# A change to a kernel

A Trainium2 kernel in Tile. Each change is traced through the code before it is run; then its result is given, and at the end why.

## The inputs

From the reference program:

~~~python
D_MODEL = 1024
BATCH = 1
SEQ = 256
DEPTH = 2
GRID_W = 64
CTX_LEN = 256
ROPE_BASE = 10000.0
N_MOD = 6
MLA_HEADS = 8
MLA_Q_RANK = 256
MLA_KV_RANK = 128
MLA_NOPE = 64
MLA_ROPE = 32
MLA_V = 64
MLA_SCALE = (MLA_NOPE + MLA_ROPE) ** -0.5
Q_BLOCK = 128
RET_HEADS = 8
RET_DK = 64
RET_DV = 64
RET_CHUNK = 128
DN_HEADS = 8
DN_DK = 128
DN_DV = 128
DN_CONV = 5
DN_CHUNK = 64
PEER_HEADS = 8
PEER_KEYS = 128
PEER_N = PEER_KEYS * PEER_KEYS
PEER_QDIM = 256
PEER_TOPK = 16
PEER_BLOCK = 128
DEEPNORM_ALPHA = (2 * DEPTH) ** 0.25
DEEPNORM_BETA = (8 * DEPTH) ** -0.25
N_EVEN = (DEPTH + 1) // 2
N_ODD = DEPTH // 2
AR_SIZES = (MLA_Q_RANK, MLA_KV_RANK, MLA_ROPE, RET_HEADS * RET_DK, RET_HEADS * RET_DK, RET_HEADS * RET_DV, RET_HEADS * RET_DV)
AR_IN = MLA_Q_RANK + MLA_KV_RANK + MLA_ROPE + 2 * RET_HEADS * RET_DK + 2 * RET_HEADS * RET_DV
AR_OUT = MLA_HEADS * MLA_V + RET_HEADS * RET_DV
DN_IN = 2 * DN_HEADS * DN_DK + 2 * DN_HEADS * DN_DV + 4 * DN_HEADS
~~~

The reference program's inputs, by name, type and shape:

~~~text
x: float32 [1, 256, 1024]
c: float32 [1, 1024]
ctx: float32 [1, 256, 1024]
c_ctx: float32 [1024]
ada_w: float32 [2, 1024, 6144]
ada_b: float32 [2, 6144]
ln1_g: float32 [2, 1024]
ln1_b: float32 [2, 1024]
ln2_g: float32 [2, 1024]
ln2_b: float32 [2, 1024]
ar_w_in: float32 [1, 1024, 2464]
mla_q_norm: float32 [1, 256]
mla_w_uq: float32 [1, 256, 768]
mla_kv_norm: float32 [1, 128]
mla_w_ukv: float32 [1, 128, 1024]
ret_gn_g: float32 [1, 512]
ar_w_out: float32 [1, 1024, 1024]
dn_w_in: float32 [1, 1024, 4128]
dn_conv: float32 [1, 5, 3072]
dn_a_log: float32 [1, 2, 8]
dn_dt_bias: float32 [1, 2, 8]
dn_norm_g: float32 [1, 128]
dn_w_out: float32 [1, 1024, 1024]
peer_w_q: float32 [2, 1024, 2048]
peer_k1: float32 [2, 8, 128, 128]
peer_k2: float32 [2, 8, 128, 128]
peer_u: float32 [2, 16384, 1024]
peer_v: float32 [2, 16384, 1024]
~~~

## The kernel

This version passes the check below. Parts that the changes do not touch are left out, as marked.

~~~python
import math
from contextlib import ExitStack
from itertools import chain, count, cycle
import numpy as np
import concourse.bass as bass
import concourse.tile as tile
from concourse import mybir
F32 = mybir.dt.float32
F32R = mybir.dt.float32r
F16 = mybir.dt.float16
I32 = mybir.dt.int32
U32 = mybir.dt.uint32
# ... lines 13 to 17 left out
P = 128
D = 1024
KD = D // P
T = 256
NTB = T // P
T2 = 2 * T
# ... lines 24 to 26 left out
NE = 128
# ... lines 28 to 31 left out
EARLY = 12, 24
# ... lines 33 to 35 left out
KLEAD = 14
STEPS = 0, 1, 1
ORDER = '30 32 20 22 24 26 34 00 02 36 04 06'
# ... lines 39 to 50 left out
def _consts():
# ... lines 52 to 100 left out
    c["own"] = (q[:, None] == np.arange(4)[None, :]).astype(np.float32)
# ... lines 102 to 104 left out
SMALL = {"ident": [P], "gt": [P], "le": [P], "lt": [P], "ge": [P], "own": [4], "par": [2], "nxt": [2, 4], "half": [2],
# ... lines 106 to 117 left out
def layout(i):
# ... lines 119 to 163 left out
    a["small"] = np.concatenate([a.pop(n).reshape(P, -1) for n in SMALL], 1)
    return a
def weave(*gens, until=None, steps=1):
    live = list(gens)
    while live:
        for g in list(live):
            if next(g, live) is live:
                live.remove(g)
        for _ in range(steps if until is not None else 0):
            next(until, None)
def pipe(gens, width, every=1):
    gens, live = list(gens), []
    for n in count():
        if not gens and not live:
            return
        if gens and len(live) < width and n % every == 0:
            live.append(gens.pop(0))
        for g in live[::-1]:
            if next(g, live) is live:
                live.remove(g)
            yield
# ... lines 185 to 187 left out
    def tile(self, *args, **kw):
        return next(self.pools).tile(*args, **kw)
# ... lines 190 to 193 left out
class Tags:
    def __init__(self, pool, **other):
        self.pool, self.other = pool, other
    def tile(self, shape, dtype, tag=None, **kw):
        pool, tag, bufs = self.other.get(tag, (self.pool, tag, kw.pop("bufs", None)))
        return pool.tile(shape, dtype, tag=tag, **{**kw, "bufs": bufs})
class Model:
# ... lines 201 to 204 left out
    def pool(self, es, name, bufs=1, space=None, side="left"):
        kw = {} if space is None else {"space": space}
        return es.enter_context(self.tc.tile_pool(name=name, bufs=bufs, side=side, reuse_waits="tile", **kw))
    def mm(self, out, l, r, start=True, stop=True):
        self.nc.tensor.matmul(out, l, r, start=start, stop=stop)
    def mm3(self, out, ls, rs, start, stop):
        m = self.mm
        m(out, ls[0], rs[0], start, False)
        m(out, ls[0], rs[1], False, False)
        m(out, ls[1], rs[0], False, stop)
    def split(self, pool, x, shape, tag, bufs=None, eng=None, hi_eng="act"):
# ... lines 216 to 230 left out
        self.c, at = {}, 0
# ... lines 232 to 252 left out
    def ada_first(self, pool, ps, xT):
# ... lines 254 to 257 left out
        for m in range(2):
            rows = pool.tile([2, D], F32, tag="adar", name=f"adar{m}", bufs=1)
            for h in range(2):
                g = 2 * m + h
                o = ps.tile([P, 512], F32, tag="ps", name=f"adap{g}")
                for k0 in range(0, KD, 4):
                    w = pool.tile([P, 4, 512], F32, tag="adaw", name=f"adaw{g}{k0}", bufs=3)
                    nc.sync.dma_start(w, self.a["ada_w"][g, :, k0:k0 + 4, :])
                    for k in range(4):
                        self.mm(o[:2, :], cc[:, k0 + k, :], w[:, k, :], k0 + k == 0, k0 + k == KD - 1)
                nc.scalar.copy(rows[:, h * 512:(h + 1) * 512], o[:2, :])
                nc.scalar.dma_start(xT[:, 2 * g:2 * g + 2, :], self.a["xT"][:, 2 * g:2 * g + 2, :])
            o = ps.tile([P, KD, 2], F32, tag="ps", name=f"adat{m}")
            for k in range(KD):
                self.mm(o[:, k, :], rows[:, k * P:(k + 1) * P], self.c["ident"][:2, :2])
# ... lines 273 to 294 left out
            o = ps.tile([P, 512], F32, tag="ps", name=f"adag{l}{m}{s}{h}")
# ... lines 296 to 299 left out
    def row_bcast(self, pool, out, col):
# ... lines 301 to 303 left out
        self.mm(out, g, self.c["ident"])
# ... lines 305 to 319 left out
    def norm_rows(self, pool, l, which, tag=None):
        rows = []
        for z in "gb":
            t = pool.tile([P, D], F32, name=f"l{z}{l}{which}", **({"tag": tag, "bufs": 2} if tag else {}))
            self.nc.gpsimd.dma_start(t, self.a[f"ln{which}_{z}"][l])
            rows.append(t)
        return rows
    def gates(self, pool, ps, l, which, streams):
        return {s: self.gate_row(pool, ps, l, 2 if which == 1 else 5, s) for s in streams}
    def norm(self, pool, x, ys, gate, z=None):
# ... lines 330 to 334 left out
        for h in range(2):
            sl = slice(h * 512, (h + 1) * 512)
            nc.vector.tensor_mul(t[:, sl], ys[h], gate[:, sl])
            if z is None:
# ... lines 339 to 344 left out
        rs = pool.tile([P, 2], F32, tag="lnrs", name=f"lnrs{n}", bufs=2)
        self.rstd(rs[:, :1], mv[:, 1:2], 1.0, "e5")
        nc.vector.scalar_tensor_tensor(rs[:, 1:], mv[:, 0:1], -1.0, rs[:, :1], ALU.mult, ALU.mult)
        nc.scalar.activation(x, t, AF.Identity, bias=rs[:, 1:], scale=rs[:, :1])
    def affine(self, eng, x, rows):
        eng.tensor_mul(x, x, rows[0])
        eng.tensor_add(x, x, rows[1])
    def modulate(self, pool, ps, l, m, x, s, hs, i0, ln):
        nc = self.nc
        sl = slice(i0 * P, (i0 + 2) * P)
# ... lines 355 to 362 left out
            o = ps.tile([P, 512], F32, tag="ps", name=f"xt{self.n}")
# ... lines 364 to 369 left out
    def norm_modulate(self, pool, ps, ln, mod, x, streams, ys, gates, hs, zs=None):
# ... lines 371 to 383 left out
    def mixer0(self, open_x, open_h):
        nc, a, c = self.nc, self.a, self.c
        es, eq, eh, ew, ep = (ExitStack() for _ in range(5))
        ps = self.pool(es, "m0ps", 8, PSUM, side="right")
        pcat = self.pool(es, "m0cat", 1, side="right")
        cat = [[pcat.tile([P, 4, T2], F32R, name=f"cat{n}{z}") for z in "hl"] for n in "ab"]
        def put(j, rows, x):
            hi, lo = cat[j // 4]
            nc.scalar.copy(hi[rows, j % 4, :], x)
            nc.vector.tensor_sub(lo[rows, j % 4, :], x, hi[rows, j % 4, :].bitcast(F32))
        pq = self.pool(eq, "m0q", 1)
        VM = pq.tile([P, 4, 512], F32, name="VM")
        rq = pq.tile([P, 4, T2], F32, name="rq")
        rk = pq.tile([P, 4, T2], F32, name="rk")
        rv = pq.tile([P, 4, 512], F32, name="rv")
        rg = pq.tile([P, 4, T2], F32, name="rg")
        kr = pq.tile([P, T2], F32, name="kr")
        ropeq = pq.tile([P, T2], F32, name="ropeq")
        cs = [pq.tile([P, 3, T2], F32R, name="cq" + z) for z in "hl"]
        ph = self.pool(eh, "m0h", 1)
        hh = ph.tile([P, KD, T2], F32R, name="h0h")
        hl = ph.tile([P, KD, T2], F32R, name="h0l")
# ... lines 406 to 412 left out
        with ExitStack() as e2:
            p = self.pool(e2, "m0ada", 1, side="right")
            xT = p.tile([P, KD, T2], F32, name="xT0")
            self.ada_first(p, ps, xT)
            ws = [weights(a["ar_in"][j], [P, KD, P], f"arw{j}") for j in range(3)]
            zs = [ps.tile([P, T2], F32, tag="ps", name=f"z{j}") for j in range(3)]
            for k in range(KD):
                for s in range(2):
                    sl = slice(s * T, (s + 1) * T)
# ... lines 422 to 429 left out
        ropek = p1.tile([P, T2], F32, name="ropek")
# ... lines 431 to 434 left out
        cq = p1.tile([P, 3, T2], F32, name="cq")
        def proj(j):
            ws = weights(a["ar_in"][j], [P, KD, P], f"arw{j}")
            o = ps.tile([P, T2], F32, tag="ps", name=f"z{j}")
# ... lines 439 to 441 left out
        def low():
            sqs = []
            for j in range(3):
                nc.scalar.copy(cq[:, j, :], zs[j])
                sq = p1.tile([P, T2], F32, tag="sq", name=f"sq{j}", bufs=3)
                nc.scalar.activation(sq, cq[:, j, :], AF.Square)
                sqs.append(sq)
            yield
            ss = ps.tile([P, 8], F32, tag="ps", name="cqss")
            for tb in range(4):
                sl = slice(tb * P, (tb + 1) * P)
                self.mm(ss[:, tb:tb + 1], sqs[0][:, sl], c["ones"][:, :1], True, False)
                self.mm(ss[:, tb:tb + 1], sqs[1][:, sl], c["ones"][:, :1], False, True)
                self.mm(ss[:, 4 + tb:5 + tb], sqs[2][:, sl], c["ones"][:, :1])
            v = p1.tile([P, 8], F32, name="cqv")
            nc.vector.tensor_scalar(v[:, :4], ss[:, :4], 1.0 / 256, 1e-6, ALU.mult, ALU.add)
            nc.vector.tensor_scalar(v[:, 4:], ss[:, 4:], 1.0 / 128, 1e-6, ALU.mult, ALU.add)
            r = p1.tile([P, 8], F32, name="cqr")
            nc.scalar.activation(r, v, AF.Sqrt)
            nc.vector.reciprocal(r, r)
            nc.vector.tensor_mul(v, v, r)
            nc.vector.tensor_mul(v, v, r)
            nc.vector.tensor_scalar(v, v, -0.5, 1.5, ALU.mult, ALU.add)
            nc.vector.tensor_mul(r, r, v)
            yield
            for b in range(2):
                o = ps.tile([P, T2], F32, tag="ps", name=f"cqb{b}")
                for tb in range(4):
                    self.row_bcast(p1, o[:, tb * P:(tb + 1) * P], r[:, b * 4 + tb:b * 4 + tb + 1])
                for i in ((0, 1), (2,))[b]:
                    g = qn[:, i:i + 1] if i < 2 else kvn
                    nc.vector.scalar_tensor_tensor(cq[:, i, :], cq[:, i, :], g, o, ALU.mult, ALU.mult)
                    nc.scalar.copy(cs[0][:, i, :], cq[:, i, :])
                    nc.vector.tensor_sub(cs[1][:, i, :], cq[:, i, :], cs[0][:, i, :].bitcast(F32))
            yield
            w = pw.tile([P, 512], F32, tag="w", name="uv", bufs=2)
            nc.sync.dma_start(w, a["uv"])
            ws = self.split(pw, w, [P, 512], "arw")
            yield
            for tb in range(4):
                o = ps.tile([P, 512], F32, tag="ps", name=f"vm{tb}")
                sl = slice(tb * P, (tb + 1) * P)
                self.mm3(o, (cs[0][:, 2, sl], cs[1][:, 2, sl]), ws, True, True)
                nc.scalar.copy(VM[:, tb, :], o)
        def key():
            o = proj(3)
            t1 = p1.tile([P, T2], F32, tag="sq", name="krt", bufs=3)
            nc.vector.tensor_mul(t1, o, ropek)
            t2 = p1.tile([P, T2], F32, tag="sq", name="krs", bufs=3)
            nc.scalar.copy(t2[64:P, :], t1[0:64, :])
            nc.vector.tensor_add(kr[64:P, :], t1[64:P, :], t2[64:P, :])
            yield
        def ret_proj(j):
            o = proj(j)
            if j >= 12:
                nc.scalar.activation(rg[:, j - 12, :], o, AF.Silu)
                yield
                return
            dst = (rq if j < 8 else rk)[:, (j - 4) % 4, :]
            nc.scalar.copy(dst, o)
            yield
            o = ps.tile([P, T], F32, tag="ps", name=f"zr{j}")
            self.mm(o, perm, dst[:, T:])
            t1 = p1.tile([P, T], F32, tag="rt", name=f"rt{j}", bufs=2)
            nc.vector.tensor_mul(t1, o, rsin)
            nc.vector.tensor_mul(dst[:, T:], dst[:, T:], rcos)
            nc.vector.tensor_add(dst[:, T:], dst[:, T:], t1)
        def ret_v():
            os = [ps.tile([P, 512], F32, tag="ps", name=f"rvp{tb}") for tb in range(4)]
            for k0 in range(0, KD, 2):
                ws = weights(a["ar_rv"][:, k0:k0 + 2, :], [P, 2, 512], f"rvw{k0}")
                for i in range(2):
                    k = k0 + i
                    for tb in range(4):
                        sl = slice(tb * P, (tb + 1) * P)
                        self.mm3(os[tb], (hh[:, k, sl], hl[:, k, sl]), (ws[0][:, i, :], ws[1][:, i, :]), k == 0, k == KD - 1)
                yield
            for tb in range(4):
                nc.scalar.copy(rv[:, tb, :], os[tb])
        with ExitStack() as e2:
            pa = self.pool(e2, "m0ada2", 1, side="right")
            self.silu_rows(pa)
            def units():
                for m in (2, 3, 4):
                    for k in range(KD):
                        self.ada_unit(pa, 0, m, k, (0, 1))
                        yield
            weave(low(), pipe([key()] + [ret_proj(j) for j in range(4, 16)], 2), units())
            weave(ret_v())
        ep.close()
        ew.close()
        eh.close()
        pr_ = self.pool(eq, "m0re", 3)
        blk = pr_.tile([P, P], F32, name="blk", bufs=1)
        nc.gpsimd.dma_start(blk, a["blk"])
# ... lines 537 to 542 stand in the diff
            nc.sync.dma_start(w[:, 2, :], a["uk"][:, h * P:(h + 1) * P])
            ws = self.split(p, w, [P, 3, P], "uqk")
            o = ps.tile([P, T2], F32, tag="ps", name=f"q{h}")
            for k in range(2):
                self.mm3(o, (ws[0][:, k, :], ws[1][:, k, :]), (cs[0][:, k, :], cs[1][:, k, :]), k == 0, k == 1)
            QT = p.tile([P, T2], F32, tag="QT", name=f"QT{h}")
            nc.vector.tensor_mul(QT, o, ropeq)
            o = ps.tile([P, T2], F32, tag="ps", name=f"k{h}")
            self.mm3(o, (ws[0][:, 2, :], ws[1][:, 2, :]), (cs[0][:, 2, :], cs[1][:, 2, :]), True, True)
            KT = p.tile([P, T2], F32, tag="KT", name=f"KT{h}")
            nc.scalar.copy(KT[0:64, :], o[0:64, :])
            nc.vector.tensor_copy(KT[64:P, :], kr[64:P, :])
            yield
            prs = []
            for s in range(2):
                nk = T * (s + 1)
                pr = p.tile([P, 2, nk], F32, tag=f"pr{s}", name=f"pr{s}{h}")
                mx = p.tile([P, 2], F32, tag="mx", name=f"mx{s}{h}", bufs=6)
                sm = p.tile([P, 2], F32, tag="sm", name=f"sm{s}{h}", bufs=6)
                os = []
                for qb in range(2):
                    q0 = s * T + qb * P
                    if s or not qb:
                        o = ps.tile([P, 512], F32, tag="ps", name=f"s{s}{h}{qb}")
                    o1 = o if s else o[:, qb * T:(qb + 1) * T]
                    self.mm(o1, QT[:, q0:q0 + P], KT[:, :nk])
                    os.append(o1)
                if s:
                    for qb in range(2):
                        nc.vector.reduce_max(mx[:, qb:qb + 1], os[qb], AX.X)
                else:
                    nc.vector.reduce_max(mx, o.rearrange("p (q k) -> p q k", q=2), AX.X)
                nc.vector.tensor_scalar_mul(mx, mx, -MLA_SCALE)
                for qb in range(2):
                    nc.scalar.activation(pr[:, qb, :], os[qb], AF.Exp, bias=mx[:, qb:qb + 1], scale=MLA_SCALE, accum_out=sm[:, qb:qb + 1])
                nc.vector.reciprocal(sm, sm)
                nc.vector.tensor_mul(pr, pr, sm.unsqueeze(2).broadcast_to([P, 2, nk]))
                prs.append(pr)
# ... lines 581 to 587 stand in the diff
                        for qb in range(2):
                            nc.tensor.transpose(o[:, i, qb * P:(qb + 1) * P], prs[s][:, qb, (kb + i) * P:(kb + i + 1) * P], c["ident"])
# ... lines 590 to 631 stand in the diff
            o = ps.tile([P, T2], F32, tag="ps", name=f"gm{hp}")
            self.mm(o, blk, of)
            nc.vector.tensor_sub(of, of, o)
            sq = p.tile([P, T2], F32, tag="gsq", name=f"gsq{hp}", bufs=2)
            nc.scalar.activation(sq, of, AF.Square)
            yield
            o = ps.tile([P, 8], F32, tag="ps", name=f"gv{hp}")
            for tb in range(4):
                self.mm(o[:, 2 * tb:2 * tb + 2], sq[:, tb * P:(tb + 1) * P], half)
            r = p.tile([P, 4, 2], F32, tag="gr", name=f"gr{hp}", bufs=2)
            self.rstd(r, o.rearrange("p (b z) -> p b z", z=2), 1.0 / 64, "e5")
            yield
            o = ps.tile([P, T2], F32, tag="ps", name=f"gb{hp}")
            for tb in range(4):
                g = p.tile([P, 2, 64], F32, tag="gbc", name=f"gbc{hp}{tb}")
                nc.vector.tensor_copy(g, r[:, tb, :].unsqueeze(2).broadcast_to([P, 2, 64]))
                self.mm(o[:, tb * P:(tb + 1) * P], g.rearrange("p z d -> p (z d)"), c["ident"])
# ... lines 649 to 655 stand in the diff
            p = self.pool(e2, "m0o", 1, side="right")
            w = []
            for k in range(KD):
                r = p.tile([P, D], F32, tag="woutr", name=f"woutr{k}", bufs=3)
                nc.sync.dma_start(r, a["ar_out"][:, k, :])
                w.append(self.split(p, r, [P, D], f"wout{k}", eng=nc.gpsimd if k % 3 == 2 else nc.vector))
                next(rest, None)
            weave(rest)
            eq.close()
            x = open_x()
            p = self.pool(e2, "m0n", 1, side="right")
            def y(tb):
                sl = slice(tb * P, (tb + 1) * P)
                ys = []
                for h in range(2):
                    hs = slice(h * 512, (h + 1) * 512)
                    o = ps.tile([P, 512], F32, tag="ps", name=f"y{tb}{h}")
                    for k in range(KD):
                        cc = cat[k // 4]
                        self.mm3(o, (cc[0][:, k % 4, sl], cc[1][:, k % 4, sl]), (w[k][0][:, hs], w[k][1][:, hs]), k == 0, k == KD - 1)
                    ys.append(o)
                return ys
            rows = self.gates(p, ps, 0, 1, (0, 1))
            h = open_h()
            self.norm_modulate(p, ps, (0, 1), (0, 3), x, (0, 1), y, rows, h)
        es.close()
        return x, h
    def query(self, l, j, u, pool, eng):
        w = pool.tile([P, KD, P], F32, tag="ur", name="wq" + u, bufs=2)
        self.nc.sync.dma_start(w, self.a["p_wq"][l, j])
        return self.split(pool, w, [P, KD, P], "us", bufs=BUFS[l], eng=eng)
    def route(self, l, hs, parts, ps, first, pd, early, rows=None):
        nc, a, c = self.nc, self.a, self.c
        nb = sum(len(tbs) for tbs in parts)
        spread_tbs = [tb for tbs in parts for tb in tbs if rows is None or tb != rows.tb]
        wd = self.dram.tile([len(spread_tbs) * P // WG, P, NE, WG], F32, name=f"W{l}")
        es = ExitStack()
        p = self.pool(es, "rt", 1, side="right")
        V = p.tile([P, nb, NH, 2, TOPK], F32, name=f"V{l}")
        I = p.tile([P, nb, NH, 2, TOPK], U32, name=f"I{l}")
        SC = p.tile([P, nb, NH, TOPK], F32, name=f"SC{l}")
        J = p.tile([P, nb, NH, TOPK], U32, name=f"J{l}")
        p = self.pool(es, "rtw", 2, side="right")
        eq_ = ExitStack()
        pq = self.pool(eq_, "rtq", 2)
        kT = pq.tile([P, 16, P], F32, name=f"kT{l}", bufs=1)
        nc.sync.dma_start(kT, a["p_k"][l])
        def top16(pool, vals, v, i, n, nm):
            w = pool.tile([P, n], F32, tag=f"tw{n}", name="tw" + nm, bufs=2)
            nc.vector.max(v[:, 0:8], vals)
            nc.vector.max_index(i[:, 0:8], v[:, 0:8], vals)
            nc.vector.match_replace(w, v[:, 0:8], vals, -3.0e38)
            nc.vector.max(v[:, 8:16], w)
            nc.vector.max_index(i[:, 8:16], v[:, 8:16], w)
        rects = ((0, 1, 16, 0), (1, 3, 8, 16), (4, 4, 4, 40), (8, 8, 1, 56))
        def project(part, j):
            tbs = parts[part]
            n, N = len(tbs), len(tbs) * P
            ts = slice(tbs[0] * P, tbs[0] * P + N)
            u = f"{l}{part}{j}"
            ws = first[j] if part == 0 and j < len(first) else self.query(l, j, u, pd, nc.gpsimd)
            o = ps.tile([P, 512], F32, tag="ps", name="pq" + u)
            for k in range(KD):
                self.mm3(o[:, :N], (ws[0][:, k, :], ws[1][:, k, :]), (hs[0][:, k, ts], hs[1][:, k, ts]), k == 0, k == KD - 1)
            q = pq.tile([P, N], F32, tag="q", name="pqs" + u)
            nc.scalar.copy(q, o[:, :N])
            yield
            o = ps.tile([P, 512], F32, tag="ps", name="sc" + u)
            for i in range(n):
                self.mm(o[:, i * P:(i + 1) * P], q[:, i * P:(i + 1) * P], kT[:, j, :])
            S = scores[part, j] = pq.tile([P, N], F32, tag="S", name="S" + u, bufs=SB)
            nc.scalar.copy(S, o[:, :N])
        def top(part, j):
            tbs = parts[part]
            n = len(tbs)
            t0 = slice(tbs[0], tbs[0] + n)
            u = f"{l}{part}{j}"
            S = scores.pop((part, j))
            h = j // 2
            for i, tb in enumerate(tbs):
# ... lines 736 to 738 left out
            if j % 2:
                cand = pq.tile([P, n, 64], F32, tag="cand", name="cand" + u)
                for r0, nr, nl, at in rects:
                    nc.vector.tensor_tensor(cand[:, :, at:at + nr * nl].rearrange("p b (r c) -> p b r c", r=nr), V[:, t0, h, 0, r0:r0 + nr].unsqueeze(3).broadcast_to([P, n, nr, nl]), V[:, t0, h, 1, :nl].unsqueeze(2).broadcast_to([P, n, nr, nl]), ALU.add)
# ... lines 743 to 745 left out
        def choose(part):
            pr = pipe([project(part, j) for j in range(16)], 2)
# ... lines 748 to 751 left out
            while True:
                ends = [next(g, pr) is pr for g in (pr, tp)]
# ... lines 754 to 759 left out
        def decode(part):
# ... lines 761 to 763 left out
            t0, u = slice(tbs[0], tbs[0] + n), f"{l}{part}"
# ... lines 765 to 790 left out
            If = p.tile([P, n, NH, 2, TOPK], F16, tag="If", bufs=min(2, len(parts)), name="If" + u)
# ... lines 792 to 811 left out
            tr = ps.tile([P, 512], F32, tag="ps", name="tr" + t)
# ... lines 813 to 820 left out
        def spread(tb, HA):
            t = f"{l}{tb}"
            for gi in range(P // OH):
# ... lines 824 to 838 left out
                for q4 in range(OH // 4):
                    o = ps.tile([P, 512], F32, tag="ps", name=f"wp{t}{gi}{q4}")
                    for i4 in range(4):
                        x = q4 * 4 + i4
                        for z in range(2):
                            self.mm(o[:, i4 * P:(i4 + 1) * P], O[:, 1, x, :], A[:, z, x, :], z == 0, z == 1)
# ... lines 845 to 850 left out
        for part, tbs in enumerate(parts):
# ... lines 852 to 862 left out
            for i, tb in enumerate(tbs):
                if i + 1 < len(tbs):
                    slots(tbs[i + 1])
                elif rows is not None:
                    rows.choose(gates[rows.tb][0], [place(rows.tb, n) for n in range(2)], hs, ps)
# ... lines 868 to 871 left out
    class Rows:
# ... lines 873 to 879 left out
        def choose(self, g, ii, hs, ps):
# ... lines 881 to 884 left out
            ts = slice(self.tb * P, (self.tb + 1) * P)
            for h in range(2):
                o = ps.tile([P, 512], F32, tag="ps", name=f"rowt{h}")
                for i in range(4):
                    for z in range(2):
                        self.m.mm(o[:, i * P:(i + 1) * P], hs[z][:, 4 * h + i, ts].bitcast(F32), c["ident"], z == 0, z == 1)
                nc.scalar.copy(self.h[:, h * 512:(h + 1) * 512], o)
        def steps(self, pool):
            m, nc = self.m, self.m.nc
            tabs = m.a["p_ur"], m.a["p_v"][0].rearrange("n p d -> (n p) d")
            rows = {}
            def gather(z, s):
                if 0 <= s < P:
                    t = rows[z, s] = pool.tile([P, D], F32, tag="row" + "uv"[z], name=f"row{'uv'[z]}{s}", bufs=RING[z])
# ... lines 899 to 901 left out
            for s in range(P + LAG):
                if s < P:
                    u = rows.pop((0, s))
# ... lines 905 to 909 left out
                if s % 4 == 1 and 5 <= s < P + 4:
                    q = slice(s - 5, s - 1)
                    nc.vector.tensor_mul(self.g[:, q], self.g[:, q], self.act[:, q])
                v = s - LAG
                if v >= 0:
                    nc.vector.scalar_tensor_tensor(self.y, rows.pop((1, v)), self.g[:, v:v + 1], self.y, ALU.mult, ALU.add)
                yield
    class Dense:
# ... lines 918 to 924 left out
        def act(self, c, ps, tag, early=True):
# ... lines 926 to 937 left out
        def run(self, wd, done, pool, psa, psv, fill, sums=None, ready=None):
# ... lines 939 to 942 left out
            def weighted(c):
# ... lines 944 to 950 left out
                g = self.g.pop(c)
# ... lines 952 to 957 left out
            def products(c0, group, tb):
                os = []
                for h in range(2):
                    sl, hl = slice(tb * P, (tb + 1) * P), slice(h * 512, (h + 1) * 512)
                    if sums is not None:
# ... lines 963 to 967 left out
                    for i, (gs, vs) in enumerate(group):
                        first = i == 0 and (sums is not None or c0 == 0)
                        last = i + 1 == len(group) and (sums is not None or c0 + i == NE - 1)
                        m.mm3(o, (gs[0][:, sl], gs[1][:, sl]), (vs[0][:, hl], vs[1][:, hl]), first, last)
                    os.append(o)
                return os
            todo = None
            for c0 in [*range(0, NE - 2 * G, G), NE - 2 * G]:
# ... lines 976 to 981 left out
                for c in range(c0, c0 + G if c0 < NE - 2 * G else NE):
                    group.append(weighted(c))
                for tb in range(nb if todo else 0):
                    os = products(*todo, tb)
                    for h in range(2 if sums is not None else 0):
                        s = sums[:, tb, h * 512:(h + 1) * 512]
                        if todo[0] == 0:
                            nc.vector.tensor_copy(s, os[h])
                        else:
                            nc.vector.tensor_add(s, s, os[h])
# ... lines 992 to 995 left out
    def deltanet(self, hs, next_h, open_x, ahead, xt):
# ... lines 997 to 999 left out
        ps, psr = self.pool(es, "m1ps", 5, PSUM, side=side), self.pool(es, "m1pr", 3, PSUM, side=side)
        both = Both(ps, psr, ps, ps, psr, ps, psr, ps)
# ... lines 1002 to 1007 left out
        kT = p.tile([P, NH, T2], F32, name="kT")
# ... lines 1009 to 1018 left out
        def gates(pw, pv):
# ... lines 1020 to 1026 left out
            o = ps.tile([P, 512], F32, tag="ps", name="abp")
# ... lines 1028 to 1032 left out
            o = ps.tile([P, 4, 32], F32, tag="ps", name="abt")
# ... lines 1034 to 1056 left out
            for n, (mf, mb) in (("negc", ("le", "ge")), ("sfx", ("gt", "lt")), ("tot", ("ones", "ones"))):
                o = ps.tile([P, 512], F32, tag="ps", name="ds" + n)
                ov = o[:, :64].rearrange("p (b u) -> p b u", b=4)
                for d, m in enumerate((mf, mb)):
                    self.mm(ov[:, :, d * 8:d * 8 + 8], c[m], sm["g"][:, :, d * 8:d * 8 + 8])
# ... lines 1062 to 1064 left out
        def heads(kind, h0, pool, bufs, ps):
# ... lines 1066 to 1068 left out
            N = T2 - t0
# ... lines 1070 to 1072 left out
            for i in range(2):
                j = kind * 8 + h0 + i
                ws = weights(a["dn_in"][j], f"{j}")
                o = ps.tile([P, 512], F32, tag="ps", name=f"dz{j}")
                step = T if kind == 1 and h0 < 4 else N
                for s in range(0, N, step):
                    sl = slice(t0 + s, t0 + s + step)
# ... lines 1080 to 1107 left out
                    o = ps.tile([P, 4, P], F32, tag="ps", name=f"dtr{n}{i}")
# ... lines 1109 to 1116 left out
            o = ps.tile([P, 512], F32, tag="ps", name="dss" + n)
            for i in range(2):
                for tb in range(nb):
                    self.mm(o[:, i * nb + tb:i * nb + tb + 1], sq[:, i, tb * P:(tb + 1) * P], c["ones"][:, :1])
# ... lines 1121 to 1125 left out
                o = ps.tile([P, 512], F32, tag="ps", name=f"qb{n}{i}")
# ... lines 1127 to 1133 left out
        def decay(pool, tg, h0, d, n, tag, bufs):
            mr, ml = (("le", "gt"), ("ge", "lt"))[d]
            u = slice(d * 8 + h0, d * 8 + h0 + 4)
            rg = pool.tile([P, 4, P], F32, tag="rg", name="rg" + n, bufs=2)
            (nc.vector if "r" in JP else nc.gpsimd).tensor_tensor(rg, c[mr].unsqueeze(1).broadcast_to([P, 4, P]), sm["g"][:, tg, u].unsqueeze(2).broadcast_to([P, 4, P]), ALU.mult)
            o = ps.tile([P, 512], F32, tag="ps", name="gd" + n)
            self.mm(o, c[ml], rg.rearrange("p u i -> p (u i)"))
# ... lines 1141 to 1148 left out
        def inv_rows(I, h0):
            while not known.issuperset(range(h0, h0 + 4)):
                yield
            for tg in range(4):
                tsl = slice(tg * P, (tg + 1) * P)
                es4 = [decay(pr, tg, h0, d, f"{tg}{h0}{d}", "E", 2)[0] for d in range(2)]
                yield
                kk = ps.tile([P, 4, P], F32, tag="ps", name=f"kk{tg}{h0}")
                for i in range(4):
                    self.mm(kk[:, i, :], kT[:, h0 + i, tsl], kT[:, h0 + i, tsl])
# ... lines 1159 to 1164 left out
                for b in range(4):
                    sl = slice(b * 32, b * 32 + 32)
# ... lines 1167 to 1189 left out
        def inv_join(I, h0, tg, d):
# ... lines 1191 to 1194 left out
            u = slice(u0, u0 + 4)
            n = f"{h0}{tg}{d}"
            def ji(b, w):
                j, i = slice(b, b + w), slice(b + w, b + 2 * w)
# ... lines 1199 to 1204 left out
            spread(X[:, tg, u, :], TX.unsqueeze(2).broadcast_to([P, 4, 4, 32]), c["own"], nc.gpsimd if "X" in JP else nc.vector)
# ... lines 1206 to 1209 left out
            o = ps.tile([P, 4, 32], F32, tag="ps", name="y" + n)
            for q in range(4):
                self.mm(o[:, q, :], O[:, q, :], TD[:, q, :])
            nc.scalar.copy(Y, o)
            yield
            o = ps.tile([P, 4, P], F32, tag="ps", name="x" + n)
            o2 = ps.tile([P, 4, 32], F32, tag="ps", name="t" + n)
            for q in range(4):
                self.mm(o2[:, q, :], X[:, tg, u0 + q, :], Y[:, q, :])
                self.mm(o[:32, q, :], Y[:, q, :], X[:, tg, u0 + q, :])
            for b in (0, 64):
                j, i = ji(b, 32)
                cc = slice(32, 64) if d else slice(0, 32)
# ... lines 1223 to 1227 left out
            o = ps.tile([P, 4, 64], F32, tag="ps", name="yy" + n)
            for q in range(4):
                self.mm(o[i, q, :], BT[j, q, i], TC[j, q, :])
            nc.scalar.copy(Y[i], o[i])
            yield
            o = ps.tile([P, 4, 64], F32, tag="ps", name="xx" + n)
            for q in range(4):
                self.mm(o[j, q, :], Y[i, q, :], X[i, tg, u0 + q, i])
            nc.scalar.mul(X[j, tg, u, i], o[j], -1.0)
        def joins(I, h0):
            return pipe([inv_join(I, h0, tg, d) for tg in range(4) for d in range(2)], 6)
# ... lines 1239 to 1241 left out
        for I, h0 in ((IA, 0), (IB, 4)):
            I.BT = pi.tile([P, 4, 8, P], F32, name=f"BT{h0}")
        IA.X = XA
        with ExitStack() as er:
            pr = self.pool(er, "dnr", 1, side=side)
            rest = after(KLEAD, pipe([heads(int(o[0]), int(o[1]), pv, 3, psr) for o in ORDER.split()], 3, 2))
            with ExitStack() as ek:
                pk = self.pool(ek, "dnk", 1)
                weave(pipe([heads(1, h0, pk, 4, both) for h0 in range(0, NH, 2)], 4, 2), gates(pk, pv), inv_rows(IA, 0), until=rest)
            weave(inv_rows(IB, 4), until=rest, steps=STEPS[0])
        pi = self.pool(ei, "dns", 1, side=side)
        for z, I in enumerate((IA, IB)):
            I.work = [pi.tile([P, 32, 32], F32, tag="sv", name=f"{n}{z}", bufs=6) for n in ("L", "Tt", "tm")]
        weave(inv_solve(IA, 0, nc.vector), until=rest, steps=STEPS[1])
        pj = self.pool(ei, "dnj", 1, side=side)
        weave(inv_solve(IB, 1, SOLVE(nc)), joins(IA, 0), until=rest, steps=STEPS[2])
        weave(rest)
        ew.close()
        ps = both
# ... lines 1261 to 1265 left out
        def queries(tb, h0):
            tg = 2 + tb
            es4 = []
            for d in range(2):
                n = f"q{tb}{h0}{d}"
                u = slice(d * 8 + h0, d * 8 + h0 + 4)
                E, rg = decay(px, tg, h0, d, n, "E", 3)
                es4.append(E)
                o = ps.tile([P, 512], F32, tag="ps", name="gr" + n)
                self.mm(o, c["ones"], rg.rearrange("p u i -> p (u i)"))
# ... lines 1276 to 1278 left out
            qk = ps.tile([P, 4, P], F32, tag="ps", name=f"qk{tb}{h0}")
            for i in range(4):
                self.mm(qk[:, i, :], kT[:, h0 + i, tg * P:(tg + 1) * P], qT[:, h0 + i, tb * P:(tb + 1) * P])
            for d in range(2):
                u = slice(d * 8 + h0, d * 8 + h0 + 4)
                nc.vector.tensor_mul(AT[:, tb, u, :], qk, es4[d])
            yield
        def recur(s, d, h0):
            for step in range(NTB):
                tb = step if d == 0 else NTB - 1 - step
                tg = 2 * s + tb
                tsl = slice(tg * P, (tg + 1) * P)
                u0 = d * 8 + h0
                u = slice(u0, u0 + 4)
                n = f"{s}{step}{d}{h0}"
                zero = s == 0 and step == 0
                last = s == 1 and step == NTB - 1
                if not last:
                    o = ps.tile([P, 4, P], F32, tag="ps", name="kt" + n)
# ... lines 1298 to 1305 left out
                else:
                    o = ps.tile([P, 4, P], F32, tag="ps", name="ks" + n)
                    for q in range(4):
                        self.mm(o[:, q, :], kT[:, h0 + q, tsl], S[:, u0 + q, :])
# ... lines 1310 to 1313 left out
                o = ps.tile([P, 4, P], F32, tag="ps", name="tr" + n)
                for q in range(4):
                    self.mm(o[:, q, :], (IB if h0 else IA).X[:, tg, d * 4 + q, :], R[:, q, :])
# ... lines 1317 to 1319 left out
                if not last:
                    so = ps.tile([P, 4, P], F32, tag="ps", name="s" + n)
                    for q in range(4):
                        self.mm(so[:, q, :], kd[:, q, :], vn[:, q, :])
                if s:
                    o = ps.tile([P, 4, P], F32, tag="ps", name="o" + n)
                    for q in range(4):
                        self.mm(o[:, q, :], S[:, u0 + q, :], QD[:, tb, u0 + q, :], True, False)
                        self.mm(o[:, q, :], vn[:, q, :], AT[:, tb, u0 + q, :], False, True)
                    osl = slice(tb * P, (tb + 1) * P)
# ... lines 1330 to 1335 left out
                elif not last:
# ... lines 1337 to 1346 left out
        weave(*[recur(0, d, 4) for d in range(2)], pipe([queries(tb, h0) for h0 in (0, 4) for tb in range(NTB)], 2))
# ... lines 1348 to 1353 left out
        rows = self.norm_rows(pn, 0, 2)
        for i in range(2):
            self.affine(nc.gpsimd, xl[:, i, :], rows)
# ... lines 1357 to 1362 left out
        def gated(h):
# ... lines 1364 to 1366 left out
            o = ps.tile([P, 4], F32, tag="ps", name=f"oss{h}")
            for i in range(4):
                self.mm(o[:, i:i + 1], sq[:, i, :], c["ones"][:, :1])
# ... lines 1370 to 1372 left out
            o = ps.tile([P, 512], F32, tag="ps", name=f"orb{h}")
# ... lines 1374 to 1380 left out
            for k in (h, h + 1):
# ... lines 1382 to 1384 left out
                for tb in range(NTB):
                    for hf in range(2):
                        if k == 0:
                            ys.append(ps.tile([P, 512], F32, tag="ps", name=f"yo{tb}{hf}"))
                        sl, hl = slice(tb * P, (tb + 1) * P), slice(hf * 512, (hf + 1) * 512)
                        self.mm3(ys[tb * 2 + hf], (yh[:, k, sl], yl[:, k, sl]), (ws[0][:, hl], ws[1][:, hl]), k == 0, k == KD - 1)
        self.dbg("oT", oT)
        weave(pipe([gated(h) for h in range(0, NH, 2)], 3))
# ... lines 1393 to 1397 left out
def build(nc, tc, a, out, dbg=None, upto="all"):
    es = ExitStack()
    with es:
# ... lines 1401 to 1404 left out
        def open_x():
            t = m.pool(es, "x").tile([P, 4, D], F32, name="x")
            nc.sync.dma_start(t, a["x"])
            xs.append(t)
# ... lines 1409 to 1415 left out
        pools0, pools1, first = [], [], []
        def ahead(l, pools):
            pools.append(m.pool(e2, f"dense{l}", 1))
            first[:] = [m.query(l, j, f"{l}0{j}", pools[0], nc.vector) for j in range(2)]
        def first_h():
            h = pair(m.pool(eh, "hp0", 1), T2, "hp0")
# ... lines 1422 to 1426 left out
        ep, ps = phase("r0ps")
        ROW = 3
        rows = m.Rows(m, ROW, m.pool(ed, "rows", 1, side="right"))
        dense = m.Dense(m, 0, h, 3, *pools0, EARLY[0])
        wd = m.route(0, h, ((0, 1, 2, 3),), ps, first, dense.p, lambda: dense.early(e2, ps), rows)
# ... lines 1432 to 1435 left out
        steps = rows.steps(m.pool(ed, "rowring", 1, side="right"))
        ea = ExitStack()
        pa = m.pool(ea, "ada1", 1, side="right")
        units = [(0, 5, k, (0, 1)) for k in range(KD)] + [(1, mm, k, (0, 1) if mm < 2 else (1,)) for mm in range(6) for k in range(KD)]
        fill = {}
        for i, u in enumerate(units):
            fill.setdefault(12 + 2 * i, []).append(lambda u=u: m.ada_unit(pa, *u))
        kept = {}
        def affine():
            rows = m.norm_rows(pa, 0, 1, "adat")
            for t in x[:4]:
                m.affine(nc.gpsimd, t, rows)
# ... lines 1448 to 1453 left out
        for i in range(P + LAG):
            fill.setdefault(8 + i * 112 // (P + LAG), []).append(lambda: next(steps))
        last = dense.run(wd, EARLY[0], *pools, fill)
        def ys(tb):
            return [rows.y[:, i * 512:(i + 1) * 512] for i in range(2)] if tb == ROW else last(tb)
# ... lines 1459 to 1471 left out
        with ed:
            ep, ps = phase("r1ps")
            dense = m.Dense(m, 1, h, 2, *pools1, EARLY[1])
            wd = m.route(1, h, ((0, 1),), ps, first, dense.p, lambda: dense.early(e2, ps))
# ... lines 1476 to 1480 left out
            rows = m.norm_rows(pn, 1, 2)
            gates = m.gates(pn, psm, 1, 2, (1,))
            def affine():
                rows = m.norm_rows(pn, 1, 1)
                for t in x[2:4]:
                    m.affine(nc.gpsimd, t, rows)
            last = dense.run(wd, EARLY[1], *pools, {2: [affine]})
            for tb in range(2):
                m.norm(pn, x[2 + tb], last(tb), gates[1])
                for h, eng in enumerate((nc.vector, nc.gpsimd)):
                    hs = slice(h * 512, (h + 1) * 512)
                    m.affine(eng, x[2 + tb][:, hs], [r[:, hs] for r in rows])
# ... lines 1493 to 1505 left out
~~~

## The check

Each version is built for the chip and then run in the instruction-level simulator with its race detector on. The run must end, and the outputs must be finite and agree with the reference within bounds. A version can fail by a data race, a semaphore race, a deadlock, NaN or inf, wrong values, a read of memory that it has not written, or a refusal by the build. The simulator fills memory that was never written with NaN and refuses most reads of bytes that still belong to an earlier tile. Tile gives a tile its slot at its first write; tiles of one tag take their slots in the order in which the code first writes them, while other ready work may be reordered; a deadlock over slots is found when the kernel is built.

## Change 1, to the kernel above

~~~diff
--- before.py
+++ after.py
@@ -537,6 +537,7 @@
         half, gng = c["half"], c["gn_g"]
         ea = ExitStack()
         p = self.pool(ea, "m0at", 3)
+        first = []
         def attend(h):
             w = p.tile([P, 3, P], F32, tag="uqk", name=f"uqk{h}")
             nc.sync.dma_start(w[:, :2, :], a["uq"][:, :, h * P:(h + 1) * P])
@@ -581,7 +582,7 @@
                 yield
             pTs = []
             for s in range(2):
-                pT = p.tile([P, 2 * (s + 1), T], F32, tag=f"pT{s}", name=f"pT{s}{h}")
+                pT = p.tile([P, 2 * (s + 1), T], F32, tag=f"pT{s}", name=f"pT{s}{h}", bufs=4)
                 for kb in range(0, 2 * (s + 1), 2):
                     o = ps.tile([P, 2, T], F32, tag="ps", name=f"pt{s}{h}{kb}")
                     for i in range(2):
@@ -590,42 +591,49 @@
                     nc.scalar.copy(pT[:, kb:kb + 2, :], o)
                 pTs.append(pT)
                 yield
-            r0 = (h % 2) * 64
-            rows = slice(r0, r0 + 64)
+            if h % 2 == 0:
+                first.append(pTs)
+                return
+            both = (first.pop(0), pTs)
             o = ps.tile([P, T2], F32, tag="ps", name=f"oa{h}")
             for s in range(2):
                 nk = 2 * (s + 1)
                 for kb in range(nk):
-                    self.mm(o[rows, s * T:(s + 1) * T], VM[:, kb, h * 64:(h + 1) * 64], pTs[s][:, kb, :], kb == 0, kb == nk - 1)
-            put(h // 2, rows, o[rows])
+                    for z in range(2):
+                        self.mm(o[z * 64:z * 64 + 64, s * T:(s + 1) * T], VM[:, kb, (h - 1 + z) * 64:(h + z) * 64], both[z][s][:, kb, :], kb == 0, kb == nk - 1)
+            put(h // 2, slice(0, P), o)
             yield
         def retain(hp):
             p = pr_
-            oo = None
+            dec = []
             for z in range(2):
                 h = 2 * hp + z
                 ds = p.tile([P, 2, T], F32, tag="ds", name=f"ds{h}", bufs=2)
                 nc.sync.dma_start(ds, a["dself"][h])
                 dc = p.tile([P, 2, T], F32, tag="dc", name=f"dc{h}", bufs=2)
                 nc.sync.dma_start(dc, a["dctx"][h])
-                rows = slice(z * 64, z * 64 + 64)
-                sds = []
-                for s, b0, dec in ((0, 0, ds), (1, 0, dc), (1, 2, ds)):
-                    o = ps.tile([P, 2, T], F32, tag="ps", name=f"rs{h}{s}{b0}")
-                    for sb in range(2):
-                        k0 = (b0 + sb) * P
-                        self.mm(o[:, sb, :], rk[rows, hp, k0:k0 + P], rq[rows, hp, s * T:(s + 1) * T])
-                    sd = p.tile([P, 2, T], F32, tag="sd", name=f"sd{h}{s}{b0}", bufs=6)
-                    nc.vector.tensor_mul(sd, o, dec)
-                    sds.append((s, b0, sd))
-                    yield
-                if oo is None:
-                    oo = ps.tile([P, T2], F32, tag="ps", name=f"or{hp}")
-                for s, b0, sd in sds:
-                    for sb in range(2):
+                dec.append((ds, dc))
+            rows = [slice(z * 64, z * 64 + 64) for z in range(2)]
+            sds = []
+            for s, b0, own in ((0, 0, 0), (1, 0, 1), (1, 2, 0)):
+                os = [ps.tile([P, 2, T], F32, tag="ps", name=f"rs{hp}{z}{s}{b0}") for z in range(2)]
+                for sb in range(2):
+                    k0 = (b0 + sb) * P
+                    for z in range(2):
+                        self.mm(os[z][:, sb, :], rk[rows[z], hp, k0:k0 + P], rq[rows[z], hp, s * T:(s + 1) * T])
+                for z in range(2):
+                    sd = p.tile([P, 2, T], F32, tag="sd", name=f"sd{hp}{z}{s}{b0}", bufs=10)
+                    nc.vector.tensor_mul(sd, os[z], dec[z][own])
+                    sds.append((s, b0, z, sd))
+                yield
+            oo = ps.tile([P, T2], F32, tag="ps", name=f"or{hp}")
+            for i in range(0, 6, 2):
+                for sb in range(2):
+                    for s, b0, z, sd in sds[i:i + 2]:
+                        h = 2 * hp + z
                         first, last = sb == 0 and b0 == 0, sb == 1 and (s == 0 or b0 == 2)
-                        self.mm(oo[rows, s * T:(s + 1) * T], rv[:, b0 + sb, h * 64:(h + 1) * 64], sd[:, sb, :], first, last)
-                yield
+                        self.mm(oo[rows[z], s * T:(s + 1) * T], rv[:, b0 + sb, h * 64:(h + 1) * 64], sd[:, sb, :], first, last)
+            yield
             of = p.tile([P, T2], F32, tag="of", name=f"of{hp}", bufs=2)
             nc.scalar.copy(of, oo)
             yield
@@ -649,7 +657,7 @@
             nc.vector.tensor_mul(of, of, o)
             nc.vector.scalar_tensor_tensor(of, of, gng[:, hp:hp + 1], rg[:, hp, :], ALU.mult, ALU.mult)
             put(4 + hp, slice(0, P), of)
-        rest = pipe([retain(hp) for hp in range(4)], 2)
+        rest = pipe([retain(hp) for hp in range(4)], 2, 3)
         weave(pipe([attend(h) for h in range(NH)], 3), until=rest)
         ea.close()
         with ExitStack() as e2:
~~~

### Trace

**1. The diff by hunk.**
- Hunk 1: adds a Python list `first` in `mixer0`.
- Hunk 2: tags `pT0`/`pT1` go from 3 bufs to 4.
- Hunk 3, `attend`: an even head parks `pTs` and returns. An odd head writes both heads into one `oa` bank, and `put` takes 128 partitions.
- Hunk 3, `retain`: both heads' `ds`/`dc` are loaded first. `rs` tiles come in pairs, `sd` goes from 6 bufs to 10, and `oo` is allocated after all six `sd`.
- Hunk 4: `rest` is `pipe(..., 2, 3)`.

**2. Names.** `retain` assigns `first, last`, so `first` is local there and does not touch the list. `attend` only calls methods on `first`, so it reads the closure. `own` indexes `(ds, dc)`: the triples (0,0,0), (1,0,1), (1,2,0) give ds, dc, ds, the old pairing. The new `rs{hp}{z}{s}{b0}` names are distinct.

**3. Does the odd head pop the right partner?** Segments of `attend` between yields: a (q, k), b (s0), c (s1), d (pT0), e (pT1), f (park or `oa`), and g (odd only, end). With width 3 and one start per round, the starts are h0:0, h1:1, h2:2. h0 returns in round 5, so h3 starts at 6. h1 leaves at 7 and h2 at 7, so h4 starts at 8 and h5 at 9. h3 leaves at 12 and h4 at 13, giving h6:13 and h7:14. Segment f falls at 5, 6, 7, 11, 13, 14, 18, 19. The list sees append, pop in strict alternation: h1 takes h0, h3 takes h2, h5 takes h4, h7 takes h6. The list is never empty at a pop.

**4. Can the pT ring lock?** pT0 is first written in d, at rounds 3, 4, 5, 9, 11, 12, 16, 17. Head 4 takes head 0's slot in round 11, and head 0's last read is in round 6. Head 6 (round 16) needs head 2's slot, read in round 11. Head 7 (17) needs head 3's, read in 11. pT1 is one round later with the same readers. Every release precedes the claim in code order. `pr`, `QT` and `KT` of h3 start after h0 has ended.

**5. `oa` arithmetic.** At h=1, z=0 reads `VM[:, kb, 0:64]` with `both[0]` (head 0) into partitions 0–63; z=1 reads columns 64:128 into partitions 64–127. At h=7 the columns are 384:448 and 448:512. For s=1, kb runs 0..3 with start at 0 and stop at 3. Two groups are open in one bank, but the Trainium skill's PSUM page makes `first_mm` clear only the bank × quadrants written: z=0 touches quadrants 0 and 1, z=1 touches 2 and 3. The s=1 start clears bits over s=0's columns, not data, and s=0 is complete by then. The operands use all 128 rows, so the two differ by column tile only. `put(h // 2, slice(0, P), o)` fills the same cat rows as two half writes did; its vector subtract has one PSUM input.

**6. `rs` pairs.** The operands sit on partitions 0–63 and 64–127, which are different row tiles. Would they meet in one bank? `os[0]` and `os[1]` are separate 2 KiB tiles, [2,256] fp32 each, so two banks. Both `sb` writes of one tile use the same row tile.

**7. `oo` flags.** Pair i=0 (s=0): first at sb 0, last at sb 1. Pair i=2 (s=1, b0=0): first at sb 0, nothing at sb 1. Pair i=4 (b0=2): nothing, then last at sb 1. The s=0 group closes before s=1 opens; z separates by quadrants. `rv` takes blocks 0, 1, then 0..3. These are the old sums.

**8. The `retain` schedule.** Segments: r1–r3 (two `rs` each), r4 (`oo`), r5 (copy), r6 `gm`, r7 `gv`, r8 `gb`. A starts at 0, B at 3; A ends at 7, so C starts at 9; B ends at 10, so D starts at 12. Is sd=10 enough? In round 3 B goes first (`live[::-1]`) and writes 2 while A's 6 await r4: 8 live. The same holds for D and C in round 12. `ds`/`dc` with 2 bufs: A's last use is r3 in round 2, B's loads come in round 3. `of`: B's r5 and A's r8 meet in round 7, two live of two.

**9. Can PSUM's 8 slots lock on `oo`?** It is the only PSUM tile here held across a yield. A writes it in rest round 3 and copies it in rest round 4. Between them comes attend round 4: h2 in c (2), h1 in d (1), h0 in e (2), so 5. Then B's r2 goes before A's r5: 2 more. That makes 7 tiles after `oo`, 8 with it: exactly the ring. The seventh needs a slot of a tile older than `oo` or one of the intervening ones, all read by instructions earlier in the code. B: its `oo` in round 6 is followed by A's `gv` (1) and attend round 7 (1). C: attend round 13 gives h6 a (2), h5 e (2), h4 f (0), plus D's r2 (2): 6. No claim depends on a later copy.

**10. Space while attending.** KiB per partition: cat 32, `m0q` 56, `m0re` 38.1, `m0at` about 68 (uqk 4.5 plus split 9, QT/KT 12, pr 18, pT 24, small 0.4). This is about 194 plus constants, below roughly 208.

**11. Space in `m0o`.** `eq` is still open while the output weights are split. In bytes:
- `m0cat`: 32768.
- `m0q`: 5×8192 + 2×2048 + 2×6144 = 57344.
- `m0re`: blk 512, ds 4096, dc 4096, sd 20480, of 4096, gsq 4096, gr 64, gbc 1536 = 38976 (was 30784).
- `m0o`: woutr 12288 + 16×4096 = 77824.

The total is 206912 of about 212,800, leaving about 5,900 for constants and modulation vectors. The visible constants are five or six [P] rows (about 3 KiB) and small columns. The bodies of `split`, the constant load and the pool for the ada results are left out, so the rest cannot be formed. Nothing printed exceeds the remainder; the question stays open but is not a finding.

**12. Tail of `rest`.** D ends in round 19, and attend's last head leaves in round 20. The `next(rest, None)` calls and `weave(rest)` then find it finished, before `eq.close()`.

**13. Weighing.** No fault follows from the printed lines. The riskiest new access is the interleaved accumulation in one `oa`/`oo` bank, closed by `o[z * 64:z * 64 + 64, ...]` and `rows[z]` lying in disjoint quadrants. The PSUM ring is exactly full but releases in order. The remaining doubt is a build refusal for space in `m0o`. The forecast is a pass.

Verdict before the run: it passes the check (chance of passing: 84 in 100).

### Result

The version passed the check. It also gave the right result on a Trainium2 chip.

## Why change 1 passed

A near version deadlocked:

~~~text
DeadlockException: Deadlock detected!
Tile ds3_1283 (needed by I-1284, InstDMACopy from kernel.py::612) is waiting for a slot of tag 'ds' of pool 'm0re' (bufs=3); all of that tag's slots are held by ds0_1238, ds1_1242, ds2_1279.
Tile dc3_1285 (needed by I-1286, InstDMACopy from kernel.py::614) is waiting for a slot of tag 'dc' of pool 'm0re' (bufs=3); all of that tag's slots are held by dc0_1240, dc1_1244, dc2_1281.
Tile uqkh60_1926 (needed by I-1928, InstActivation from kernel.py::221) is waiting for a slot of tag 'uqkh' of pool 'm0at' (bufs=3); all of that tag's slots are held by uqkh57_1523, uqkh58_1659, uqkh59_1719.
[cut]
~~~

From that version to this one:

~~~diff
--- before.py
+++ after.py
@@ -609,11 +609,11 @@
             for z in range(2):
                 h = 2 * hp + z
-                ds = p.tile([P, 2, T], F32, tag="ds", name=f"ds{h}", bufs=3)
+                ds = p.tile([P, 2, T], F32, tag="ds", name=f"ds{h}", bufs=2)
                 nc.sync.dma_start(ds, a["dself"][h])
-                dc = p.tile([P, 2, T], F32, tag="dc", name=f"dc{h}", bufs=3)
+                dc = p.tile([P, 2, T], F32, tag="dc", name=f"dc{h}", bufs=2)
                 nc.sync.dma_start(dc, a["dctx"][h])
                 dec.append((ds, dc))
             rows = [slice(z * 64, z * 64 + 64) for z in range(2)]
-            oo = None
+            sds = []
             for s, b0, own in ((0, 0, 0), (1, 0, 1), (1, 2, 0)):
                 os = [ps.tile([P, 2, T], F32, tag="ps", name=f"rs{hp}{z}{s}{b0}") for z in range(2)]
@@ -622,18 +622,17 @@
                     for z in range(2):
                         self.mm(os[z][:, sb, :], rk[rows[z], hp, k0:k0 + P], rq[rows[z], hp, s * T:(s + 1) * T])
-                sds = []
                 for z in range(2):
-                    sd = p.tile([P, 2, T], F32, tag="sd", name=f"sd{hp}{z}{s}{b0}", bufs=6)
+                    sd = p.tile([P, 2, T], F32, tag="sd", name=f"sd{hp}{z}{s}{b0}", bufs=10)
                     nc.vector.tensor_mul(sd, os[z], dec[z][own])
-                    sds.append(sd)
-                yield
-                if oo is None:
-                    oo = ps.tile([P, T2], F32, tag="ps", name=f"or{hp}")
+                    sds.append((s, b0, z, sd))
+                yield
+            oo = ps.tile([P, T2], F32, tag="ps", name=f"or{hp}")
+            for i in range(0, 6, 2):
                 for sb in range(2):
-                    first, last = sb == 0 and b0 == 0, sb == 1 and (s == 0 or b0 == 2)
-                    for z in range(2):
+                    for s, b0, z, sd in sds[i:i + 2]:
                         h = 2 * hp + z
-                        self.mm(oo[rows[z], s * T:(s + 1) * T], rv[:, b0 + sb, h * 64:(h + 1) * 64], sds[z][:, sb, :], first, last)
-                yield
+                        first, last = sb == 0 and b0 == 0, sb == 1 and (s == 0 or b0 == 2)
+                        self.mm(oo[rows[z], s * T:(s + 1) * T], rv[:, b0 + sb, h * 64:(h + 1) * 64], sd[:, sb, :], first, last)
+            yield
             of = p.tile([P, T2], F32, tag="of", name=f"of{hp}", bufs=2)
             nc.scalar.copy(of, oo)
@@ -659,5 +658,5 @@
             nc.vector.scalar_tensor_tensor(of, of, gng[:, hp:hp + 1], rg[:, hp, :], ALU.mult, ALU.mult)
             put(4 + hp, slice(0, P), of)
-        rest = pipe([retain(hp) for hp in range(4)], 2)
+        rest = pipe([retain(hp) for hp in range(4)], 2, 3)
         weave(pipe([attend(h) for h in range(NH)], 3), until=rest)
         ea.close()
~~~

The easiest place to break is the two-slot rings `ds` and `dc`. `retain` now loads both heads' tiles first: ds0 and ds1 stay in use until the `(1, 2, 0)` trip, dc0 and dc1 until `(1, 0, 1)`. The line that keeps this right is `rest = pipe([retain(hp) for hp in range(4)], 2, 3)`. The first retain makes its three trips in rounds 0, 1 and 2, and the second loads in round 3. Later starts are at 9 and 12, after the last reads in rounds 5 and 11.

The near version had `bufs=3` but `pipe(..., 2)`. Its second retain started in round 1, first in `live[::-1]`, so ds2 and ds3 were claimed before the first retain's last trip. Four tiles met three slots, as the message says: ds3 waits on ds0, ds1, ds2, and dc3 likewise. The last reads of ds0 and ds1 write later tiles of tag `sd`. Tiles of one tag are first written in code order, and an earlier `sd` multiply, `dec[z][own]` with z=1, needs ds3. That closes the cycle; this link is likely, since the cut message does not print it. The `uqkh60_1926` wait is likely a consequence.

The rule, slots held until the last reader and same-tag first writes in code order, comes from the check's text and the message.

The trace in hindsight. The forecast was right. Step 8 decided it: "A's last use is r3 in round 2, B's loads come in round 3". It covers the first pair of starts; its own start rounds 9 and 12 clear the others. Step 9 is false in its count: the `yield` of `pipe` stands inside `for g in live[::-1]`, so `weave` advances one head by one segment and then one retain by one segment, not a whole round of each. Between A's `oo` and its copy come h0 in c (2), B's r2 (2) and h2 in b (1): five PSUM tiles, six with `oo`. The largest case is C, with h4 in a (2), D's r2 (2) and h3 in c (2): six, seven with `oo`. The ring of 8 is therefore not exactly full, as steps 9 and 13 say, though the conclusion that it does not lock stands. Step 12 compares rounds of two pipes that do not run in step; its conclusion holds because the four retains need 32 calls and the heads 52. The recount confirms starts 0, 3, 9, 12 in rounds of the `rest` pipe, and 206912 bytes in step 11. The result settles the doubt left open in step 11: the build found space with the unseen constants and pools included. That step rested on left-out lines. The chip run agreed with the disjoint-quadrant reading in steps 5 and 7. The passing start spacing with other buffer counts is not run.

To carry over. When a pipelined generator is changed to load several tiles of one tag up front, compare the round of their last read with the round in which the next generator claims the tag, using the pipe's start interval and its `live[::-1]` order; one more buffer does not help if two generators overlap and need four.
